# A change to a kernel

A Trainium2 kernel in raw Bass. Each change is traced through the code before it is run; then its result is given, and at the end why.

## The inputs

From the reference program:

~~~python
D_MODEL = 1024
BATCH = 1
SEQ = 512
DEPTH = 2
CHUNK = 64
N_A_LAYERS = DEPTH // 2
N_B_LAYERS = DEPTH - N_A_LAYERS
SSM_EXPAND = 2
D_INNER = SSM_EXPAND * D_MODEL
SSM_HEAD_DIM = 64
SSM_HEADS = D_INNER // SSM_HEAD_DIM
SSM_GROUPS = 8
SSM_HEADS_PER_GROUP = SSM_HEADS // SSM_GROUPS
D_STATE = 128
D_CONV = 4
CONV_DIM = D_INNER + 2 * SSM_GROUPS * D_STATE
D_IN_PROJ = 2 * D_INNER + 2 * SSM_GROUPS * D_STATE + SSM_HEADS
DT_MIN = 1e-3
DT_MAX = 1e-1
SB_HEADS = 16
SB_HEAD_DIM = D_MODEL // SB_HEADS
SB_WIDTH = SB_HEADS * SB_HEAD_DIM
Q_BLOCK = 128
D_FF = 4 * D_MODEL
DEEPNORM_ALPHA = (2 * DEPTH) ** 0.25
DEEPNORM_BETA = (8 * DEPTH) ** -0.25
LN_EPS = 1e-5
RMS_EPS = 1e-5
DEPTH_2 = 1
HEAD_DIM = 64
RWKV_HEADS = 8
RWKV_WIDTH = RWKV_HEADS * HEAD_DIM
ATT_HEADS = 8
ATT_WIDTH = ATT_HEADS * HEAD_DIM
IDX_HEADS = 8
IDX_DIM = 64
DECAY_RANK = 64
AAA_RANK = 64
GATE_RANK = 128
MAX_TOPK = 256
ROPE_THETA = 10000.0
D_FF_2 = ((8 * D_MODEL // 3 + 255) // 256) * 256
def setup_inputs(seed=0):
    out = dict(first_inputs(seed))
    for name, value in second_inputs(seed + 1).items():
        if name != "x":
            out[name + "_2"] = value
    return out
def setup_inputs(seed=0):
    import zlib
    import numpy as np
    out = dict(_drawn_inputs(seed))
    spreads = {}
    factors = {'ssm_conv_b': 2.854, 'k_k_2': 46.237, 'k_a_2': 2.833, 'lnx_g_2': 3.516, 'lnx_b_2': 24.234}
    for name, (base, spread) in spreads.items():
        noise = np.random.default_rng([zlib.crc32(name.encode()), seed]).standard_normal(out[name].shape)
        drawn = base * np.exp(spread * noise) if base else spread * noise
        out[name] = __import__('jax').numpy.asarray(drawn.astype(out[name].dtype))
    for name, factor in factors.items():
        out[name] = (out[name] * factor).astype(out[name].dtype)
    return out
~~~

## The kernel

This version passes the check below. Parts that the changes do not touch are left out, as marked.

~~~python
import itertools
import math
from contextlib import ExitStack
from dataclasses import dataclass
import numpy as np
import concourse.bass as bass
from concourse import mybir
F32 = mybir.dt.float32
F32R = mybir.dt.float32r
ALU = mybir.AluOpType
ACT = mybir.ActivationFunctionType
AX_X = mybir.AxisListType.X
P = 128
SEQ = 512
# ... lines 15 to 30 left out
SSM_HEADS = D_INNER // 64
SSM_GROUPS = 8
HPG = SSM_HEADS // SSM_GROUPS
# ... lines 34 to 43 left out
IDXW = 512 + 64 + 8
D_FF2 = 2816
TOPK = 128
NHEAD = 8
NHP = NHEAD // 2
DECAY_UNIT = math.exp(-0.5)
REMOVED = -3.0e38
FUTURE = -1.0e38
FAR = -1.0e30
ROWS = [("mu", RW_COLS // P), ("w0", 4), ("a0", 4), ("k_k", 4), ("k_a", 4), ("r_k", 4), ("lnx_g", 4), ("lnx_b", 4),
        ("conv_b", XBC_TILES), ("norm_w", X_TILES), ("norm1_g", KD), ("norm2_g", KD)]
def host_rope():
    half = HD // 2
    inv = (np.float32(1.0) / (np.float32(10000.0) ** (np.arange(half, dtype=np.float32) * np.float32(2.0) / np.float32(HD)))).astype(np.float32)
    ang = (np.arange(SEQ, dtype=np.float32)[:, None] * inv[None, :]).astype(np.float32)
    return np.concatenate([np.cos(ang), np.sin(ang)], axis=1).astype(np.float32)
class Split:
    def __init__(self, high, low):
        self.high, self.low = high, low
class Gemm:
    def __init__(self, kit, w, k_tiles, c0, cols, feature, k_from=0, banks=BANKS, apart=1, shift=0,
                 by_tile=False):
        self.kit, self.feature, self.banks, self.apart = kit, feature, banks, apart
# ... lines 67 to 83 left out
    def bank(self, n):
        return (self.tile0 - self.phase0 + n + self.shift) % self.banks * self.apart
    def tensor(self, pe, x, after=None, norm=None):
        kit = self.kit
        i, tile = self.chunk0, self.tile0
        for j, (n, blocks) in enumerate(self.parts):
# ... lines 90 to 97 left out
            for _ in self.part(pe, x, i, tile, n, blocks):
# ... lines 99 to 103 left out
    def part(self, pe, x, i, tile, n, blocks):
        kit = self.kit
        tiles, rows = -(-n // P) if self.feature else NT, min(P, n) if self.feature else P
        order = [(b, m) for m in range(tiles) for b in range(len(blocks))] if self.by_tile else \
            [(b, m) for b in range(len(blocks)) for m in range(tiles)]
        for b, m in order:
            k0, nk = blocks[b]
            w = kit.split_ring[(i + b) % SPLIT]
            t = tile + m
            if m == 0:
                pe.wait_ge(kit.chunk_split, i + b + 1)
            if b == 0 and t - self.phase0 >= self.banks:
                pe.wait_ge(kit.tile_free, t - self.banks + 1)
            out = kit.psum[0:rows, self.bank(t - self.tile0), 0:WIDE if self.feature else n]
            for k in range(nk):
                xk = x(k0 + k)
                pairs = ((w.high, xk.high), (w.low, xk.high), (w.high, xk.low))
                for q, (wp, xp) in enumerate(pairs):
                    first = b == 0 and k == 0 and q == 0
                    last = b == len(blocks) - 1 and k == nk - 1 and q == 2
                    if self.feature:
                        mm = pe.matmul(out, wp[:, k, m * P:m * P + rows], xp, start=first, stop=last)
                    else:
                        mm = pe.matmul(out, xp[:, m * P:(m + 1) * P], wp[:, k, 0:n], start=first, stop=last)
            if b == len(blocks) - 1:
                mm.then_inc(kit.tile_ready, 1)
            elif m == tiles - 1:
                mm.then_inc(kit.part_used, 1)
            yield
# ... lines 133 to 139 left out
        kit = self.kit
# ... lines 141 to 167 left out
    def halves(self, pe, x, n, blocks, norm):
        kit = self.kit
        half = SEQ // 2
        for s in range(2):
            norm.wait_read(pe, 2 * s + 1)
            cols = slice(s * half, (s + 1) * half)
            for b, (k0, nk) in enumerate(blocks):
# ... lines 175 to 178 left out
                for m in range(n // P):
# ... lines 180 to 183 left out
                    for k in range(nk):
                        xk = x(k0 + k)
                        for q, (wp, xp) in enumerate(((w.high, xk.high), (w.low, xk.high), (w.high, xk.low))):
                            first = b == 0 and k == 0 and q == 0
                            last = b == len(blocks) - 1 and k == nk - 1 and q == 2
                            mm = pe.matmul(out, wp[:, k, m * P:(m + 1) * P], xp[:, cols], start=first, stop=last,
                                           skip_group_check=True)
# ... lines 191 to 204 left out
class Project:
    def __init__(self, kit, w, k_tiles, k_from=0, by_column=None):
        self.kit, self.by_column = kit, by_column
# ... lines 208 to 228 left out
    def bank(self, i):
        return (self.tile0 - self.phase0 + i) % BANKS
    def products(self, pe, x, i, k0, nk, t, n, first, last):
        kit = self.kit
# ... lines 233 to 244 left out
    def tensor(self, pe, x, before=None, norm=None):
        kit = self.kit
# ... lines 247 to 298 left out
class Chain:
    def __init__(self, eng, sem):
        self.eng, self.sem, self.n = eng, sem, 0
    def __call__(self, ins):
        self.n += 1
        ins.then_inc(self.sem, 1)
        self.eng.wait_ge(self.sem, self.n)
    def mark(self, ins):
        self.n += 1
        ins.then_inc(self.sem, 1)
# ... lines 309 to 311 left out
class Kit:
# ... lines 313 to 315 left out
        self.psum = self.tensor_psum("psum", [P, BANKS, WIDE])
# ... lines 317 to 336 left out
    def split_chunks(self, pool, upto):
        for i in range(self.split_done, min(upto, len(self.chunks))):
            _, _, nk, _, n = self.chunks[i]
# ... lines 340 to 343 left out
            pool.tensor_scalar(part.high[:, 0:nk, 0:n], raw, 1.0, 0.0, ALU.mult, ALU.add).then_inc(self.high_made, 1)
            pool.wait_ge(self.high_made, i + 1)
            for k in range(nk):
                low = pool.tensor_tensor(part.low[:, k, 0:n], raw[:, k, :], part.high[:, k, 0:n].bitcast(F32), ALU.subtract)
            low.then_inc(self.chunk_split, 1)
# ... lines 349 to 355 left out
    def sem(self, name):
        return self.ctx.enter_context(self.nc.semaphore(name))
def over(ap, n):
    return ap.unsqueeze(len(ap.shape)).broadcast_to(list(ap.shape) + [n])
def across(ap, n):
    return ap.unsqueeze(1).broadcast_to([ap.shape[0], n, ap.shape[1]])
# ... lines 362 to 369 left out
class Norm:
    def __init__(self, kit, m, gemm, alpha, mode, eps, gain=None, final=None):
        self.kit, self.m, self.gemm, self.alpha, self.mode, self.gain = kit, m, gemm, alpha, mode, gain
# ... lines 373 to 386 left out
    def turn(self, pe, t):
        pe.wait_ge(self.s_norm, self.tok0 + t + 1)
        for j in range(2):
            bank = self.gemm.bank(2 * t + j)
# ... lines 391 to 398 left out
    def low_parts(self, dve, t):
        m = self.m
        for j in range(2):
            dve.wait_ge(self.s_high, self.turn0 + 2 * t + j + 1)
            ps = self.turned(t, j)
            high, low = (x[:, 4 * j:4 * j + 4, t * P:(t + 1) * P] for x in (m.xin.high, m.xin.low))
            if not self.rms:
                dve.tensor_tensor(low, ps, high.bitcast(F32), ALU.subtract).then_inc(self.s_tf, 1)
            else:
                for q in range(4):
                    ins = dve.scalar_tensor_tensor(out=low[:, q], in0=ps[:, q], scalar=m.col(self.gain, 4 * j + q),
                                                   in1=high[:, q].bitcast(F32), op0=ALU.mult, op1=ALU.subtract)
                ins.then_inc(self.s_tf, 1)
# ... lines 412 to 437 left out
    def vector(self, dve):
        m = self.m
        step = self.kit.vector_chain(dve)
        for t in range(NT):
# ... lines 442 to 445 left out
            if self.mode in ("ln", "ln+rms"):
# ... lines 447 to 449 left out
                ins = dve.scalar_tensor_tensor(out=ht, in0=ht, scalar=r, in1=m.rows[:, 1, :], op0=ALU.mult, op1=ALU.add)
                if self.both:
# ... lines 452 to 457 left out
                    ins = dve.tensor_scalar(m.unit[:, t, :], ht, r, None, ALU.mult)
            elif self.mode == "rms":
                r = self.inverse(dve, step, t, 0)
                ins = dve.tensor_scalar(m.unit[:, t, :], ht, r, None, ALU.mult)
            else:
                r = self.inverse(dve, step, t, 0)
                ins = dve.scalar_tensor_tensor(out=ht, in0=ht, scalar=r, in1=m.rows[:, 0, :], op0=ALU.mult, op1=ALU.mult)
            ins.then_inc(self.s_norm, 1)
# ... lines 466 to 469 left out
    def scalar(self, act):
# ... lines 471 to 482 left out
        def high(t):
            if self.final is not None:
                return
            for j in range(2):
# ... lines 487 to 489 left out
                if not self.rms:
                    ins = act.activation(dst, ps, ACT.Copy)
                else:
                    for q in range(4):
                        ins = act.activation(dst[:, q], ps[:, q], ACT.Copy, scale=m.col(self.gain, 4 * j + q))
                ins.then_inc(self.s_high, 1)
# ... lines 496 to 502 left out
    def rows(self, act, gain, bias=None):
        act.dma_start(self.m.rows[:, 0, :], gain.partition_broadcast(P)).then_inc(self.s_rows, 16)
        if bias is not None:
            act.dma_start(self.m.rows[:, 1, :], bias.partition_broadcast(P)).then_inc(self.s_rows, 16)
def project_norm(nc, kit, m, w, k_tiles, x, alpha, tag, gain=None, mode="ln", eps="ln", late=False):
# ... lines 508 to 521 left out
    kit.norm = norm
    return tensor, vector, scalar, gpsimd
def cut_pair_masks(kit, m, pool):
    cut = Chain(pool, m.pair_masks_cut)
# ... lines 526 to 529 left out
        part = m.pair_mask[:, n, :].rearrange("p (q h r) -> p q h r", h=2, r=b)[:, :, half, :]
        lo = 0 if n == 0 else b
        cut(pool.memset(part, 1.0))
        cut(pool.affine_select(out=part, in_=part, compare_op=ALU.is_ge, fill=0.0, base=-lo,
                               pattern=[[-2 * b, P // (2 * b)], [0, b]], channel_multiplier=1))
        cut(pool.affine_select(out=part, in_=part, compare_op=ALU.is_ge, fill=0.0, base=lo + b - 1,
                               pattern=[[2 * b, P // (2 * b)], [0, b]], channel_multiplier=-1))
# ... lines 537 to 539 left out
def mlp(nc, kit, m, w1, w2, tag, mode="ln", eps="ln", gain=None):
# ... lines 541 to 543 left out
    before = kit.norm
# ... lines 545 to 556 left out
    def scalar(act):
        norm.rows(act, *m.ln_rows[tag])
        for n in range(2 * HALF):
# ... lines 560 to 564 left out
            act.activation(m.relu_tmp[:, n % 2, :], ps, ACT.Relu).then_inc(kit.tile_free, 1)
# ... lines 566 to 568 left out
            act.activation(m.hid.high[:, n % HALF, :], m.relu_tmp[:, n % 2, :], ACT.Square).then_inc(s_high, 1)
        norm.scalar(act)
    def vector(dve):
        step = kit.vector_chain(dve)
        for q in range(2):
            for n in range(q * HALF, (q + 1) * HALF):
# ... lines 575 to 579 left out
                dve.tensor_tensor(m.hid.low[:, n % HALF, :], sq, m.hid.high[:, n % HALF, :].bitcast(F32), ALU.subtract)\
# ... lines 581 to 586 left out
    kit.norm = norm
    return tensor, vector, scalar, gpsimd
def load_parameters(m, a, sp):
    at = 0
    for name, n in ROWS:
        sp.dma_start(m.par_rows[at:at + n, 0, :], a[name].rearrange("(r c) -> r c", c=P)).then_inc(m.parameter_rows_landed, 16)
        at += n
# ... lines 594 to 607 stand in the diff
@dataclass
class Inlet:
    gemm: object
    first: int
    conv: object
# ... lines 613 to 616 left out
def mamba_in(nc, kit, m, a):
# ... lines 618 to 622 left out
    kit.phase_tile0 = kit.tiles
# ... lines 624 to 640 left out
    PARAMETERS, TURNED_DT, SUMS = 2 * NT + 1, 2 * NT + 2, 2 * NT + 3
    LANDED = 16 * (len(ROWS) + 4)
    nrow = sum(n for _, n in ROWS)
# ... lines 644 to 647 left out
    def conv(dve, n):
# ... lines 649 to 655 left out
        step(dve.tensor_scalar(acc, ps, w[3], m.col("conv_b", n), ALU.mult, ALU.add))
# ... lines 657 to 659 left out
        dve.scalar_tensor_tensor(out=acc[:, 3:], in0=ps[:, :SEQ - 3], scalar=w[0], in1=acc[:, 3:],
                                 op0=ALU.mult, op1=ALU.add).then_inc(kit.tile_free, 1)
# ... lines 662 to 674 left out
    def tensor(pe):
# ... lines 676 to 679 left out
        def turn_x(n):
            t, feats, _ = x_block(n)
# ... lines 682 to 700 left out
        def decay_sums():
            pe.wait_ge(s_dt, DA)
            pe.wait_ge(m.constants_cut, CONSTANT_STEPS)
# ... lines 704 to 737 left out
    def vector(dve):
# ... lines 739 to 748 left out
        def time_steps():
            dve.wait_ge(s_xt, TURNED_DT)
            dve.tensor_tensor(m.dt_raw[:, :, :], kit.psum[:, 7, 0:P].rearrange("p (c h) -> p c h", c=NT),
                              across(m.head_rows[:, 0, :], NT), ALU.add).then_inc(s_dt, 1)
# ... lines 753 to 756 left out
            step(dve.scalar_tensor_tensor(out=m.dt[:, :, :], in0=m.dt_raw[:, :, :], scalar=0.0, in1=m.dt_abs[:, :, :],
                                          op0=ALU.max, op1=ALU.add))
            twice = m.da_twice.rearrange("p c (q h) -> p c q h", q=2)
            step.mark(dve.scalar_tensor_tensor(out=twice[:, :, 0, :], in0=m.dt[:, :, :], scalar=-1.0,
                                               in1=across(m.head_rows[:, 1, :], NT), op0=ALU.mult, op1=ALU.mult))
            step(dve.scalar_tensor_tensor(out=twice[:, :, 1, :], in0=m.dt[:, :, :], scalar=-1.0,
                                          in1=across(m.head_rows[:, 1, :], NT), op0=ALU.mult, op1=ALU.mult))
            dve.engine_nop().then_inc(s_dt, 1)
            dve.wait_ge(s_exp, SUMS_READ)
            w = m.wend[:, :, :].rearrange("p a b -> p (a b)")
# ... lines 767 to 769 left out
            low = m.sums_r[SSM_HEADS:2 * SSM_HEADS, :]
            dve.tensor_tensor(low, kit.psum[SSM_HEADS:2 * SSM_HEADS, 6, :], low.bitcast(F32), ALU.subtract)\
# ... lines 772 to 775 left out
            dve.tensor_tensor(m.wend[:, :, :], m.wend[:, :, :], m.dt[:, :, :], ALU.mult)
        dve.wait_ge(s_sel, 1)
        ident = m.ident[0:2 * SSM_HEADS, 0:2 * SSM_HEADS]
        dve.tensor_reduce(m.head_of_group, ident.rearrange("p (q r) -> p r q", r=HPG), AX_X, ALU.add)
        step(dve.tensor_reduce(m.group_twice, ident.rearrange("p (q r) -> p q r", r=HPG), AX_X, ALU.add))
        dve.tensor_tensor(m.group_r, m.group_twice[:, 0:SSM_GROUPS], m.group_twice[:, SSM_GROUPS:2 * SSM_GROUPS], ALU.add)
# ... lines 782 to 792 left out
    def scalar(act):
        def turned(n):
# ... lines 795 to 797 left out
            act.activation(dst, kit.psum[:, BK + n % 2, :].rearrange("p (c d) -> p c d", c=NT), ACT.Copy).then_inc(s_tf, 1)
        def time_steps():
            act.wait_ge(s_par, LANDED)
            act.activation(m.head_rows[:, 1, :], m.head_rows[:, 1, :], ACT.Exp).then_inc(s_exp, 1)
            g0.wait_free(act, NT - 1)
            act.activation(m.dt_rows, gd.wait_tile(act, 0)[0:SSM_HEADS, :], ACT.Copy).then_inc(kit.tile_free, 1)
            act.wait_ge(s_dt, ABS)
            act.activation(m.dt_abs[:, :, :], m.dt_abs[:, :, :], ACT.Exp, scale=-1.0).then_inc(s_exp, 1)
            act.wait_ge(s_exp, 2)
# ... lines 807 to 813 stand in the diff
            act.wait_ge(s_dt, TO_END)
            act.activation(m.wend[:, :, :], m.wend[:, :, :], ACT.Exp).then_inc(s_exp, 1)
        for n in range(2 * NT):
            _, feats, cols = x_block(n)
            act.wait_ge(s_xt, n + 1)
            act.activation(m.xin.high[:, feats, cols], kit.psum[:, n % 4, :].rearrange("p (q c) -> p q c", q=4),
                           ACT.Copy).then_inc(s_xh, 1)
        act.wait_ge(s_xt, PARAMETERS)
        act.activation(m.par_cols[:, 0, 0:nrow], kit.psum[:, 7, 0:nrow], ACT.Copy)
        act.activation(m.par_cols[:, 1, :], kit.psum[:, 7, P:2 * P], ACT.Copy).then_inc(s_xh, 1)
# ... lines 824 to 831 left out
    def gpsimd(pool):
        base = Chain(pool, s_base)
        fills = [(m.ident, 0.0), (m.ones, 1.0), (m.upper, 1.0), (m.upper_strict, 1.0),
# ... lines 835 to 840 left out
        cut = Chain(pool, s_sel)
        cut.mark(pool.affine_select(out=m.ident[:, :], in_=m.ident[:, :], compare_op=ALU.not_equal, fill=1.0, base=0,
                                    pattern=[[-1, P]], channel_multiplier=1))
        cut.wait()
# ... lines 845 to 848 left out
class StateSpaceCore:
    PART = 2 * NT
    STEPS = NT * SSM_GROUPS
    GW = HPG * 64
    SUMS, DECAYS, OUTPUTS, TURNS = 1, 3, 5, 7
# ... lines 854 to 856 left out
    def __init__(self, nc, kit, m, a):
        self.kit, self.m, self.a = kit, m, a
        self.inlet = m.inlet
        self.g = Gemm(kit, a["w_in"], KD, 0, D_INNER, False, banks=NT, apart=2, shift=2)
        self.pieces = [2 + (i in self.LONGER) for i in range(self.STEPS)]
        assert self.AHEAD + sum(self.pieces) == 5 * 4 * NT
        self.over = []
        for j in range(SSM_GROUPS // 2):
# ... lines 865 to 870 stand in the diff
        self.s_xw = kit.sem("weighted_x_ready")
        self.s_skip = kit.sem("skip_term_ready")
        self.s_y = kit.sem("chunk_products_ready")
        self.s_new = kit.sem("chunk_state_added")
        self.s_fold = kit.sem("chunk_output_added")
# ... lines 876 to 891 left out
    def heads(self, g):
        return slice(g * HPG, (g + 1) * HPG)
# ... lines 894 to 896 left out
        kit, m = self.kit, self.m
# ... lines 898 to 903 left out
    def start(self, pe, t, n):
        if n == 0:
            self.g.wait_free(pe, self.g.count - NT + t)
        elif t == 0:
            pe.wait_ge(self.s_e, self.STEPS)
            pe.wait_ge(self.s_fold, self.STEPS)
# ... lines 910 to 917 left out
    def between(self, pe, n, b, t):
        left = [k for i in range(self.STEPS, self.STEPS + 2 * NT) for k in self.turns(i)]
# ... lines 920 to 923 left out
    def tensor(self, pe):
        kit, m = self.kit, self.m
# ... lines 926 to 928 left out
        def go_on(n):
            nonlocal done
            for _ in range(n):
# ... lines 932 to 934 left out
                done += 1
        def decays(i):
            c, g = self.split(i)
            if i == 0:
                pe.wait_ge(kit.tile_free, last.gemm.tile0)
# ... lines 940 to 950 stand in the diff
            if c == 0:
                pe.wait_ge(last.s_silu, X_TILES + SSM_GROUPS + g + 1)
            if i >= 1:
                pe.wait_ge(self.s_mix, i)
                pe.wait_ge(self.s_new, self.states(i))
            pe.matmul(kit.psum[:, self.SUMS, 0:P], m.bcF[:, g, blk], m.bcF[:, SSM_GROUPS + g, blk],
                      start=True, stop=True).then_inc(self.s_cb, 1)
        def outputs(i):
# ... lines 959 to 967 left out
            pe.wait_ge(self.s_mix, i + 1)
            if c < NT - 1:
                pe.matmul(kit.psum[:, self.SUMS, P:P + self.GW], m.bTok[:, c, g * P:(g + 1) * P], m.xw[:, i % 2, :],
                          start=True, stop=True)
            for r in range(HPG):
                mm = pe.matmul(yb[:, r * 64:(r + 1) * 64], m.decay[:, r, :], m.xdt[:, i % 2, r * 64:(r + 1) * 64],
# ... lines 974 to 986 stand in the diff
        def exp(i):
            c, g = self.split(i)
# ... lines 989 to 997 stand in the diff
                act.wait_ge(self.s_gated, n - NT + 1)
            act.activation(self.gate(n % NT), ps, ACT.Silu).then_inc(kit.tile_free, 1)
        def squares(j, t):
            act.wait_ge(self.s_gated, NT * j + t + 1)
            if t == 0 and j >= 1:
# ... lines 1003 to 1009 left out
        def inverse(j):
            r = m.gstd[:, :, 2 * j:2 * j + 2]
            act.wait_ge(self.s_ss, 2 * NT * (j + 1))
            act.activation(r, m.gss[:, :, 2 * j:2 * j + 2], ACT.Ln, bias=m.eps["rms"], scale=1.0 / self.GW).then_inc(self.s_rms, 1)
            act.wait_ge(self.s_rms, 2 * j + 1)
            act.activation(r, r, ACT.Exp, scale=-0.5).then_inc(self.s_rms, 1)
        def normalise(j):
            act.wait_ge(self.s_rms, 2 * j + 2)
            for t in range(NT):
                for g in (2 * j, 2 * j + 1):
                    act.activation(self.x(t, g), self.x(t, g), ACT.Copy, scale=m.gstd[:, t, g:g + 1]).then_inc(self.s_norm, 1)
        def high(k):
            act.wait_ge(self.s_tr, k + 1)
            act.activation(m.y_tile(k).high, kit.psum[:, self.TURNS, :], ACT.Copy, scale=m.col("norm_w", k))\
               .then_inc(self.s_yh, 1)
        for i in range(self.STEPS + 9):
            if i < self.STEPS:
                exp(i)
            if i == self.STEPS:
                act.wait_ge(self.s_y, self.STEPS)
# ... lines 1030 to 1046 left out
    def gpsimd(self, pool):
        kit, m = self.kit, self.m
        def weigh(i):
            c, g = self.split(i)
            x = self.by_head(self.x(c, g))
            if i >= 2:
                pool.wait_ge(self.s_y, i - 1)
            ins = pool.tensor_tensor(self.by_head(m.xdt[:, i % 2, :]), x, over(m.dt[:, c, self.heads(g)], 64), ALU.mult)
            if c < NT - 1:
                ins = pool.tensor_tensor(self.by_head(m.xw[:, i % 2, :]), x, over(m.wend[:, c, self.heads(g)], 64), ALU.mult)
            ins.then_inc(self.s_xw, 1)
# ... lines 1058 to 1064 left out
        for i in range(self.STEPS):
            weigh(i)
            skip(i)
            if i >= NT:
                kit.split_chunks(pool, self.g.chunk0 + 3 + (4 * (i - NT) + 2) // 7)
        kit.split_chunks(pool, self.g.last_chunk + SPLIT)
    def vector(self, dve):
# ... lines 1072 to 1081 stand in the diff
            yb, new = kit.psum[:, self.OUTPUTS, :], kit.psum[:, self.SUMS, P:P + self.GW]
            dve.wait_ge(self.s_y, i + 1)
            if c == 0:
                dve.tensor_copy(s, new).then_inc(self.s_new, 1)
            elif c < NT - 1:
                dve.wait_ge(self.s_new, self.states(i - 1))
                st(dve.tensor_tensor(self.by_head(s), self.by_head(s), over(m.eend[:, c, self.heads(g)], 64), ALU.mult))
                dve.tensor_tensor(s, s, new, ALU.add).then_inc(self.s_new, 1)
            dve.wait_ge(self.s_skip, i + 1)
            if c == 0:
                dve.tensor_tensor(y, y, yb[:, 0:self.GW], ALU.add).then_inc(self.s_fold, 1)
            else:
                st.mark(dve.tensor_tensor(y, y, yb[:, 0:self.GW], ALU.add))
                st(dve.tensor_tensor(self.by_head(m.ytmp), self.by_head(yb[:, self.GW:2 * self.GW]),
                                     over(m.ecs[:, c, self.heads(g)], 64), ALU.mult))
                dve.tensor_tensor(y, y, m.ytmp, ALU.add).then_inc(self.s_fold, 1)
# ... lines 1098 to 1102 left out
        def low(k):
            dve.wait_ge(self.s_yh, k + 1)
            dve.scalar_tensor_tensor(out=m.y_tile(k).low, in0=kit.psum[:, self.TURNS, :], scalar=m.col("norm_w", k),
# ... lines 1106 to 1108 left out
        for i in range(self.STEPS + 9):
            if 1 <= i <= self.STEPS:
                fold(i - 1)
            if i < self.STEPS:
# ... lines 1113 to 1119 left out
            for k in self.turns(i):
                low(k)
# ... lines 1122 to 1128 left out
    before = kit.norm
# ... lines 1130 to 1146 left out
def sb_attend(nc, kit, m, a):
# ... lines 1148 to 1160 left out
    SPANS = [(2, 896, 384, (2, 3)), (1, 512, 384, (1,)), (0, 0, 512, (0,))]
    NS = len(SPANS)
    def bank(h, b, q=None):
# ... lines 1164 to 1169 left out
    def own_queries(buf, h, n):
        _, c, w, blocks = SPANS[n]
# ... lines 1172 to 1231 left out
    def scalar(act):
# ... lines 1233 to 1238 left out
        def ln(h):
            for n, (bk, c, w, _) in enumerate(SPANS):
# ... lines 1241 to 1243 left out
                ins = act.activation(m.sp[:, h % 2, c:c + w], kit.psum[:, 3 * (h % 2) + bk, 0:w], ACT.Abs)
            ins.then_inc(s_soft, 1)
            act.wait_ge(s_soft, 3 * h + 1)
            t = m.sp[:, h % 2, :]
            act.activation(t, t, ACT.Exp, scale=-1.0).then_inc(s_soft, 1)
            act.wait_ge(s_soft, 3 * h + 2)
            act.activation(t, t, ACT.Ln, bias=m.one).then_inc(s_soft, 1)
# ... lines 1251 to 1253 left out
        for h in range(SB_HEADS + 2):
# ... lines 1255 to 1258 left out
            if h >= 3 and h % 2 == 1:
                p = (h - 3) // 2
                act.wait_ge(s_o, p + 1)
                act.activation(m.xin.high[:, p, :], kit.psum[:, 6 + p % 2, :], ACT.Copy).then_inc(s_oh, 1)
# ... lines 1263 to 1269 left out
    def vector(dve):
# ... lines 1271 to 1280 left out
        def cut(h, n, newer):
            dve.wait_ge(kit.vector_step, step.n - newer)
            own = own_queries(m.sp, h, n)
            dve.tensor_tensor(own, own, across(m.upper_strict[:, :], own.shape[1]), ALU.mult).then_inc(s_lo, 1)
        def low(p):
# ... lines 1286 to 1293 left out
    def gpsimd(pool):
        def sums(h):
# ... lines 1296 to 1304 left out
            pool.tensor_tensor(later(h, 0, 2 * P), packed(m.sp, h, 1, 2 * P), later(h, 1), ALU.add).then_inc(s_t, 1)
        sums(0)
        for h in range(SB_HEADS):
            if h + 1 < SB_HEADS:
                sums(h + 1)
            for n in range(NS):
                pool.wait_ge(s_w, NS * h + n + 1)
                for b in SPANS[n][3]:
                    w = weights(h, b)[:, 0:P]
                    ins = pool.affine_select(out=w, in_=w, compare_op=ALU.is_gt, fill=0.0, base=0, pattern=[[1, P]],
                                             channel_multiplier=-1)
            ins.then_inc(s_cut, 1)
# ... lines 1317 to 1330 left out
def second_front(nc, kit, m, a):
# ... lines 1332 to 1339 left out
    before = kit.norm
    WIDE_ROWS = [12, 13, 4, 5, 6, 7, 0, 1, 2, 3, 8, 9, 10, 11]
    STEPS = NT * NHEAD
# ... lines 1343 to 1387 left out
    def bias(t):
# ... lines 1389 to 1398 left out
    def tensor(pe):
# ... lines 1400 to 1410 left out
        def turn_index(t):
            pe.wait_ge(s_rot, t + 1)
            for j in range(2):
# ... lines 1414 to 1416 left out
                bank = 4 + n % 4
# ... lines 1418 to 1435 left out
        def turn_qk(t):
            if t == 0:
                pe.wait_ge(s_relu, STEPS)
# ... lines 1439 to 1448 left out
        def logits(p):
# ... lines 1450 to 1459 left out
            for s in range(2):
                pe.matmul(kit.psum[:, 4 + s, 0:n], m.ident_r[:, :], bias(t), start=False, stop=True).then_inc(s_lg, 1)
# ... lines 1462 to 1480 left out
        for _ in gj.stream(pe, m.x_tile):
# ... lines 1482 to 1526 left out
    def scalar(act):
        act.dma_start(m.rope[:, :, :], a["rope"].rearrange("(t p) c -> p t c", p=P)).then_inc(s_cs, 16)
        def take(g, n):
# ... lines 1530 to 1533 left out
            act.activation(dst, ps[:, 0:w], ACT.Copy).then_inc(kit.tile_free, 1)
        def copy_index(t):
            act.wait_ge(s_tr, 2 * t + 2)
            ps = kit.psum[:, 4 + (2 * t) % 4, :]
            act.activation(m.idxF[:, :, block(t)], ps.rearrange("p (q c) -> p q c", q=4), ACT.Copy).then_inc(s_tf, 1)
# ... lines 1539 to 1541 left out
            act.activation(m.kidx[64:P, block(t)], ps[64:P, P:2 * P], ACT.Copy).then_inc(s_tf, 1)
        def relu(i):
# ... lines 1544 to 1547 left out
            act.activation(m.relu[:, i % 2, 0:n], kit.psum[:, 4 + i % 4, 0:n], ACT.Relu).then_inc(s_relu, 1)
        def copy_qk(t):
            for j in range(2):
# ... lines 1551 to 1553 left out
                if j == 0:
                    act.activation(m.attq[:, :, block(t)], ps, ACT.Copy, scale=HD ** -0.5).then_inc(s_qf, 1)
                else:
                    act.activation(m.attk[:, :, block(t)], ps, ACT.Copy).then_inc(s_qf, 1)
        def own_part(n):
# ... lines 1559 to 1561 left out
            act.activation(m.rwF[:, f, :], ps, ACT.Copy, scale=m.rest_mu[:, f:f + 1]).then_inc(s_sh, 1)
# ... lines 1563 to 1569 left out
        def copy(i):
# ... lines 1571 to 1574 left out
            else:
                act.wait_ge(s_acc, STEPS)
            act.activation(m.probT[:, i % 2, 0:n], kit.psum[:, 6, 0:n], ACT.Copy).then_inc(s_tc, 1)
        def normalise(p):
            n = pair(p)[2]
            act.wait_ge(s_inv, p + 1)
            for s in range(2):
                x = m.prob[:, (2 * p + s) % 4, 0:n]
                act.activation(x, x, ACT.Copy, scale=m.prec[:, s, :]).then_inc(s_sc, 1)
        def sparse_out(p):
            t, hp, n = pair(p)
            act.wait_ge(s_o, p + 1)
            act.activation(m.ybF[:, hp, block(t)], kit.psum[:, 7, 0:P], ACT.Copy).then_inc(s_yc, 1)
        for n in range(gi.count):
            take(gi, n)
        act.activation(m.kidx[0:NARROW, :], gj.wait_tile(act, 0)[0:NARROW, :], ACT.Copy).then_inc(kit.tile_free, 1)
        act.wait_ge(s_tr, 1)
        act.activation(m.idxTok[:, :, ATT:IDXW], kit.psum[:, 5, 0:NT * NARROW].rearrange("p (t c) -> p t c", t=NT),
                       ACT.Copy).then_inc(s_tf, 1)
# ... lines 1594 to 1638 left out
        for t in range(NHP):
            act.wait_ge(s_ds, t + 1)
            e, cs, prev = m.eF[t], m.cs[t], m.sg[:, t, :]
# ... lines 1642 to 1662 left out
    def vector(dve):
# ... lines 1664 to 1754 left out
        for t in range(NHP):
# ... lines 1756 to 1759 left out
            cs, sg = m.cs[t], m.sg[:, t, :]
# ... lines 1761 to 1781 left out
def rwkv_scan(nc, kit, m, a):
# ... lines 1783 to 1803 left out
    s_y = kit.sem("recurrent_out_ready")
# ... lines 1805 to 1851 left out
    def tensor(pe):
# ... lines 1853 to 1975 left out
        def outputs(c):
            d = c % 2
            for q in range(NHP):
                for g in range(2):
                    pe.matmul(quad(7)[rows(g), q], m.SA[:, head(2 * q + g)], m.br[d][:, g, q, :], start=True, stop=False,
                              skip_group_check=True)
# ... lines 1982 to 2042 left out
    def scalar(act):
        def copies(c):
            d = c % 2
            if c >= 2:
                act.wait_ge(s_y, c - 1)
            for n, dst in enumerate((m.kapC, m.betC, m.gamC, m.vC)):
                act.wait_ge(s_tt, 4 * c + n + 1)
                act.activation(dst[d][:, :], kit.psum[:, 4 + n, :], ACT.Copy).then_inc(s_tr, 1)
        def far(c):
            act.wait_ge(s_ne, 2 * c + 2)
            for g in range(2):
                ins = act.activation(groups(m.farL[c % 2][rows(1)])[:, g], far_half(g), ACT.Copy)
            ins.then_inc(s_fc, 1)
        def level_u(c, lv):
            s = c % 2
            act.wait_ge(s_u[s], product(c, lv))
            act.activation(groups(m.U[s]), level_part(c, 0), ACT.Copy).then_inc(s_uc[s], 1)
        def level_y(c, lv):
            s = c % 2
            act.wait_ge(s_yt[s], version(c, lv))
            act.activation(groups(m.Yc[s]), level_part(c, 256), ACT.Copy).then_inc(s_yu[s], 1)
        def diagonal(c):
# ... lines 2065 to 2069 left out
            for h in range(2):
                ins = act.activation(full[rows(h), :, rows(h)], m.Xc[s][rows(h)], ACT.Copy)
            ins.then_inc(s_xf, 1)
        def mixes(c):
            act.wait_ge(s_z, 3 * c + 1)
            act.activation(m.D[:, :], kit.psum[:, 7, :], ACT.Copy).then_inc(s_sa, 1)
            act.wait_ge(s_z, 3 * c + 2)
            act.activation(m.WT, quad(4), ACT.Copy).then_inc(s_sa, 1)
        def corrections(c):
            act.wait_ge(s_z, 3 * c + 3)
            sa = m.SA[:, :].rearrange("p (q g d) -> p q g d", g=2, d=64)
            for g in range(2):
                ins = act.activation(sa[:, :, g, :], kit.psum[:, 5 + g, 0:NHP * 64].rearrange("p (q d) -> p q d", d=64),
                                     ACT.Copy, scale=-1.0)
            ins.then_inc(s_sa, 1)
        def outputs(c):
            act.wait_ge(s_y, c + 1)
            act.activation(m.yaF[:, :, block(c)], quad(7), ACT.Copy).then_inc(s_yc, 1)
# ... lines 2088 to 2124 left out
    def gpsimd(pool):
# ... lines 2126 to 2133 left out
        cut = Chain(pool, s_z0)
# ... lines 2135 to 2148 left out
    def vector(dve):
# ... lines 2150 to 2163 left out
        def pairs(c, n):
            d = c % 2
            dve.wait_ge(s_pr, 3 * c + n + 1)
            if c >= 2 and n == 0:
                dve.wait_ge(s_y, c - 1)
            dst = (m.gk, m.br, m.gr)[n][d]
            cut = m.upper_strict if n == 0 else m.upper
            for g in range(2):
                dve.tensor_tensor(dst[:, g], quad(PAIR_BANKS[n][g]), across(cut[:, :], NHP), ALU.mult).then_inc(s_pm, 1)
# ... lines 2173 to 2183 left out
        def new_state(c):
# ... lines 2185 to 2187 left out
            if c > 0:
                ins = dve.tensor_tensor(s, old, new, ALU.add)
            else:
                ins = dve.tensor_copy(s, new)
            ins.then_inc(s_st, 1)
# ... lines 2193 to 2218 left out
def finish_merge(nc, kit, m, a):
# ... lines 2220 to 2246 left out
    SUMS, BONUS, SQUARES, GATE, SPREAD = (NHP * n for n in range(5))
    def bank(n):
        return kit.psum[:, 5 + n % 3, :]
    def tensor(pe):
# ... lines 2251 to 2254 left out
        def sums(t):
            if t >= 3:
                pe.wait_ge(s_cen, t - 2)
            pe.matmul(bank(t), m.halves[:, :], m.yaF[:, t, :], start=True, stop=True).then_inc(s_fp, 1)
# ... lines 2259 to 2263 left out
        for t in range(NHP):
# ... lines 2265 to 2269 left out
            pe.matmul(bank(4 + t), m.halves[:, :], m.bonus[:, t, :], start=True, stop=True).then_inc(s_fp, 1)
# ... lines 2271 to 2276 left out
        for t in range(NHP):
# ... lines 2278 to 2281 left out
            pe.matmul(bank(8 + t), m.g_up[:, t * P:(t + 1) * P], m.rwF[:, 13, :], start=True, stop=True).then_inc(s_fp, 1)
# ... lines 2283 to 2303 left out
    def scalar(act):
# ... lines 2305 to 2317 left out
        for t in range(NHP):
            act.wait_ge(s_fp, GATE + t + 1)
            act.activation(m.outgateF[:, t, :], bank(8 + t), ACT.Copy).then_inc(s_gr, 1)
            gate(0, t)
        for t in range(NHP):
            act.wait_ge(s_bv, t + 1)
            act.activation(m.bonus[:, t, :], m.bonus[:, t, :], ACT.Identity, bias=m.col("lnx_b", t)).then_inc(s_bb, 1)
        for t in range(NHP):
            act.activation(m.ybR.high[:, t, :], m.ybF[:, t, :], ACT.Copy).then_inc(s_ybh, 1)
        for t in range(NHP):
            act.wait_ge(s_done, t + 1)
            act.activation(m.yaR.high[:, t, :], m.yaF[:, t, :], ACT.Copy).then_inc(s_yah, 1)
        for n in range(4, 8):
            gate(0, n)
        for j in range(PARTS):
# ... lines 2333 to 2335 left out
            for n in range(4):
                act.wait_ge(s_sum, 4 * j + n + 1)
                act.activation(m.mergedR.high[:, 4 * j + n, :], m.gate_a[:, n, :], ACT.Copy).then_inc(s_high, 1)
    def vector(dve):
# ... lines 2340 to 2344 left out
        for t in range(NHP):
            dve.wait_ge(s_fp, SUMS + t + 1)
            y = m.yaF[:, t, :]
            dve.scalar_tensor_tensor(out=y, in0=bank(t), scalar=-1.0 / HD, in1=y, op0=ALU.mult, op1=ALU.add).then_inc(s_cen, 1)
            dve.scalar_tensor_tensor(out=m.bonus[:, t, :], in0=m.rwF[:, t, :], scalar=m.col("r_k", t),
                                     in1=m.rwF[:, 4 + t, :], op0=ALU.mult, op1=ALU.mult).then_inc(s_bo, 1)
        for t in range(NHP):
            dve.wait_ge(s_fp, BONUS + t + 1)
            dve.tensor_tensor(m.bonus[:, t, :], m.rwF[:, 8 + t, :], bank(4 + t), ALU.mult).then_inc(s_bv, 1)
# ... lines 2354 to 2359 left out
        for t in range(NHP):
            y = m.yaF[:, t, :]
            dve.wait_ge(s_fp, SPREAD + t + 1)
            dve.tensor_tensor(y, y, bank(12 + t), ALU.mult).then_inc(s_nr, 1)
# ... lines 2364 to 2370 left out
            dve.tensor_tensor(m.yaR.low[:, t, :], y, m.yaR.high[:, t, :].bitcast(F32), ALU.subtract).then_inc(s_yal, 1)
# ... lines 2372 to 2374 left out
        for j, (ga, gb, ya, yb) in enumerate(plan):
# ... lines 2376 to 2381 left out
            for n in range(4):
                dve.tensor_tensor(m.gate_a[:, n, :], m.gate_a[:, n, :], m.gate_b[:, n, :], ALU.add).then_inc(s_sum, 1)
# ... lines 2384 to 2390 left out
def ffn(nc, kit, m, a, final):
# ... lines 2392 to 2401 left out
    before = kit.norm
# ... lines 2403 to 2433 left out
    def vector(dve):
        n = 0
        for q, sub in enumerate(plan):
            for gg, gu in sub:
# ... lines 2438 to 2444 left out
                for i in range(gu.count):
                    dve.wait_ge(s_high, n + i + 1)
                    k = n + i - HALF[q]
                    dve.tensor_tensor(m.hid.low[:, k, :], m.gate_a[:, (n + i) % 4, :],
                                      m.hid.high[:, k, :].bitcast(F32), ALU.subtract).then_inc(s_hid, 1)
# ... lines 2450 to 2456 left out
HID = 16
BIG = 20768
class Memory:
    def __init__(self, kit):
# ... lines 2461 to 2464 left out
        self.ident, self.ones, self.upper, self.upper_strict, self.halves, self.neg_ones, self.neg_lower = \
            (consts[:, n] for n in range(7))
        self.ident_r = kit.tensor_sb("exact_identity", [P, P], F32R)[:, :]
        masks_at = kit.nc.sbuf_base
        self.pair_mask = self.own(kit, "pair_masks", 8, P)
        early = kit.nc.alloc_sbuf_tensor_at("decay_sums_by_head", [P, 2, HPG, P], F32R, offset=masks_at)
        self.head_of_group = kit.tensor_sb("head_of_group", [P, HPG])[0:2 * SSM_HEADS, :]
# ... lines 2472 to 2494 left out
        hid = kit.nc.alloc_sbuf_tensor_at("hidden_split", [P, 2, HID, SEQ], F32R, offset=big_at)
        self.hid = Split(hid[:, 0], hid[:, 1])
        self.col0, at = {}, 0
        for name, n in ROWS:
            self.col0[name] = at
            at += n
        self.rest_mu = self.par_cols[:, 0, at:at + RW_COLS // P]
        self.spare = kit.nc.alloc_sbuf_tensor_at("recurrent_second_set", [P, SPARE], F32,
                                                 offset=kit.split_at)
# ... lines 2504 to 2510 stand in the diff
        self.dt_rows = self.part(b, 14 * SEQ, SEQ)[0:SSM_HEADS, :]
        pairs = 2 * SSM_HEADS
# ... lines 2513 to 2519 stand in the diff
        self.xw = self.part(b, 9216, 2, HPG * 64)
        self.xT_tok = self.part(b, BIG - 8192, NT, D_INNER)
        self.y = self.xT_tok
        self.bTok = self.h
        self.state = self.part(r, 0, 2, HPG * 64)
# ... lines 2525 to 2553 left out
        self.bias_r = self.hid.low[:, 0:3, :].rearrange("p a b -> p (a b)")
# ... lines 2555 to 2563 left out
        self.cs = [self.part(mem, at, SEQ) for mem, at in ((s, 0), (s, 512), (b, 19456), (b, 19968))]
# ... lines 2565 to 2596 left out
    def part(self, mem, at, *dims):
        ap = mem[:, at:at + int(np.prod(dims))]
        names = "abcd"[:len(dims)]
        if len(dims) == 1:
            return ap
        return ap.rearrange(f"p ({' '.join(names)}) -> p {' '.join(names)}", **dict(zip(names, dims)))
    def col(self, name, k):
        return self.par_cols[:, 0, self.col0[name] + k:self.col0[name] + k + 1]
def build(nc, a, out):
    with ExitStack() as ctx:
        kit = Kit(nc, ctx)
# ... lines 2608 to 2653 left out
        def _(sp):
# ... lines 2655 to 2670 left out
        def _(pe):
            run(pe, 0)
        @block.vector
        def _(dve):
            run(dve, 1)
        @block.scalar
        def _(act):
            run(act, 2)
        @block.gpsimd
        def _(pool):
# ... lines 2681 to 2713 left out
~~~

## The check

Each version is built for the chip and then run in the instruction-level simulator with its race detector on. The run must end, and the outputs must be finite and agree with the reference within bounds. A version can fail by a data race, a semaphore race, a deadlock, NaN or inf, wrong values, a read of memory that it has not written, or a refusal by the build. The simulator fills memory that was never written with NaN and refuses most reads of bytes that still belong to an earlier tile. The race detector takes semaphore waits and drains, with what follows from them, as order. Queue order serves between TensorE's matmuls and transposes, except in the row-tile case below; on another engine it does not order a compute instruction's write after an earlier compute instruction's read, whatever the distance. It also counts as data races, when nothing orders them, two engines on one PSUM bank and 32-partition quadrant, reads included; two matmuls from different row tiles of one tiling mode into one bank and quadrant; and two Pool instructions in which different Q7 cores both read or both write the same 16 partitions, the cores being counted from each operand's start partition. A wait on an engine's compute instruction covers its earlier compute instructions. Most reads of SBUF or PSUM bytes last written under another tensor's name are refused, padding included.

## Change 1, to the kernel above

~~~diff
--- before.py
+++ after.py
@@ -594,14 +594,13 @@
     sp.dma_start(m.par_rows[:, 1, :], a["conv_w"].rearrange("j (r c) -> (j r) c", c=P)).then_inc(m.parameter_rows_landed, 16)
     for n, ap in enumerate((a["dt_bias"], a["a_log"], a["ssm_d"])):
         sp.dma_start(m.head_rows[:, n, :], ap.partition_broadcast(P)).then_inc(m.parameter_rows_landed, 16)
-CONSTANT_STEPS = 7
+CONSTANT_STEPS = 6
 def more_constants(kit, m, pool):
     cut = Chain(pool, m.constants_cut)
     for t, sign, b in ((m.upper, 1, 0), (m.upper_strict, 1, -1), (m.neg_lower, -1, 0)):
         cut.mark(pool.affine_select(out=t[:, :], in_=t[:, :], compare_op=ALU.is_ge, fill=0.0, base=b,
                                     pattern=[[sign, P]], channel_multiplier=-sign))
     cut(pool.tensor_scalar(m.ident_r, m.ident, 1.0, 0.0, ALU.mult, ALU.add))
-    cut(pool.tensor_scalar(m.past_r, m.upper, -FAR, FAR, ALU.mult, ALU.add))
     cut(pool.memset(m.halves[0:64, 0:64], 1.0))
     cut(pool.memset(m.halves[64:P, 64:P], 1.0))
     assert cut.n == CONSTANT_STEPS
@@ -807,7 +806,7 @@
             act.activation(m.dt_abs[:, :, :], m.dt_abs[:, :, :], ACT.Ln, bias=m.one).then_inc(s_exp, 1)
             act.wait_ge(s_xt, SUMS)
             cs, end = kit.psum[:, 7, 0:P], kit.psum[:, 7, P:2 * P]
-            act.activation(m.ncs[:, :, :].rearrange("p a b -> p (a b)"), cs, ACT.Copy, scale=-1.0)
+            act.activation(m.cs_cols[:, :, :].rearrange("p a b -> p (a b)"), cs, ACT.Copy)
             act.activation(m.ecs[:, :, :].rearrange("p a b -> p (a b)"), cs, ACT.Exp)
             act.activation(m.eend[:, :, :].rearrange("p a b -> p (a b)"), end, ACT.Exp).then_inc(s_exp, 1)
             act.activation(m.sums_r, kit.psum[0:2 * SSM_HEADS, 6, :], ACT.Copy).then_inc(s_exp, 1)
@@ -865,6 +864,7 @@
             at = [i for i in range(self.STEPS) if self.AHEAD + sum(self.pieces[:i + 1]) >= 4 * NT * (j + 2)]
             self.over.append(at[0])
         self.s_dec = kit.sem("decay_exponents_ready")
+        self.s_fall = kit.sem("decay_fall_ready")
         self.s_e = kit.sem("decay_matrix_ready")
         self.s_cb = kit.sem("cb_ready")
         self.s_mix = kit.sem("mix_matrix_ready")
@@ -940,11 +940,9 @@
             if i >= 1:
                 pe.wait_ge(self.s_e, i)
             bank = kit.psum[:, self.DECAYS, :]
-            pe.matmul(bank.rearrange("p (h l) -> p h l", h=HPG), m.ident_r[:, :], across(m.past_r[:, :], HPG),
-                      start=True, stop=True, skip_group_check=True)
             sums = m.sums_by_head[c // 2][:, c % 2].rearrange("p r l -> p (r l)")
             pe.matmul(bank, m.group_r[:, g:g + 1].broadcast_to([2 * SSM_HEADS, P]), sums,
-                      start=False, stop=True, skip_group_check=True).then_inc(self.s_dec, 1)
+                      start=True, stop=True).then_inc(self.s_dec, 1)
         def products(i):
             c, g = self.split(i)
             blk = slice(c * P, (c + 1) * P)
@@ -974,13 +972,15 @@
                                start=True, stop=True)
             mm.then_inc(self.s_y, 1)
         go_on(self.AHEAD)
+        decays(0)
         for i in range(self.STEPS):
-            decays(i)
             go_on(1)
             products(i)
             for k in self.turns(i):
                 self.turn(pe, k)
             go_on(self.pieces[i] - 1)
+            if i + 1 < self.STEPS:
+                decays(i + 1)
             outputs(i)
     def scalar(self, act):
         kit, m = self.kit, self.m
@@ -989,9 +989,14 @@
             act.wait_ge(self.s_dec, i + 1)
             for r in range(HPG):
                 h = g * HPG + r
-                ins = act.activation(m.decay[:, r, :], kit.psum[:, self.DECAYS, r * P:(r + 1) * P], ACT.Exp,
-                                     bias=m.ncs[:, c, h:h + 1])
-            ins.then_inc(self.s_e, 1)
+                fall = kit.psum[:, self.DECAYS, r * P:(r + 1) * P]
+                ins = act.activation(fall, fall, ACT.Relu, bias=m.cs_cols[:, c, h:h + 1], scale=-1.0)
+            ins.then_inc(self.s_fall, 1)
+            act.wait_ge(self.s_fall, i + 1)
+            if i >= 1:
+                act.wait_ge(self.s_y, i)
+            act.activation(m.decay[:, :, :].rearrange("p r l -> p (r l)"), kit.psum[:, self.DECAYS, :], ACT.Exp, scale=-1.0)\
+               .then_inc(self.s_e, 1)
         def silu(n):
             ps = self.g.wait_tile(act, n)
             if n >= NT:
@@ -1072,10 +1077,10 @@
         kit, m = self.kit, self.m
         st = kit.vector_chain(dve)
         def mix(i):
+            dve.wait_ge(self.s_cb, i + 1)
+            st(dve.tensor_tensor(m.past_cb, kit.psum[:, self.SUMS, 0:P], m.upper, ALU.mult))
             dve.wait_ge(self.s_e, i + 1)
-            dve.wait_ge(self.s_cb, i + 1)
-            dve.tensor_tensor(m.decay[:, :, :], m.decay[:, :, :], across(kit.psum[:, self.SUMS, 0:P], HPG), ALU.mult)\
-               .then_inc(self.s_mix, 1)
+            dve.tensor_tensor(m.decay[:, :, :], m.decay[:, :, :], across(m.past_cb, HPG), ALU.mult).then_inc(self.s_mix, 1)
         def fold(i):
             c, g = self.split(i)
             y, s = self.x(c, g), m.state[:, g % 2, :]
@@ -2504,7 +2509,7 @@
         b, r, s = self.big, self.rows_mem, self.small
         self.par_rows = self.part(b, 0, 2, P)
         self.da_twice = self.part(r, 0, NT, 2 * SSM_HEADS)
-        self.dt_raw, self.dt_abs, self.dt, _, self.ncs, self.ecs, self.eend, self.wend = \
+        self.dt_raw, self.dt_abs, self.dt, _, self.cs_cols, self.ecs, self.eend, self.wend = \
             (self.part(s, n * P, NT, SSM_HEADS) for n in range(8))
         self.ytmp = self.part(s, 0, HPG * 64)
         self.bcF = self.part(b, 0, 2 * SSM_GROUPS, SEQ)
@@ -2513,7 +2518,7 @@
         self.sums_r = self.hid.high[0:pairs, 15, :]
         self.sums_by_head = [early[0:pairs], self.hid.low[0:pairs, 6:8, :].rearrange("p a b -> p (a b)")
                              .rearrange("p (c r l) -> p c r l", c=2, r=HPG)]
-        self.past_r = self.hid.low[:, 8, 0:P]
+        self.past_cb = self.part(b, 12288, P)
         self.xring = self.part(b, 8192, 8, SEQ)
         self.decay = self.part(b, 8192, HPG, P)
         self.xdt = self.part(b, 8704, 2, HPG * 64)
~~~

### Trace

1. Hunks in order.
   - `CONSTANT_STEPS` goes 7→6, and the Pool op writing `m.past_r` goes.
   - ACT writes `m.cs_cols` = +cs from bank 7, in place of `m.ncs` = −cs.
   - New semaphore `s_fall`.
   - `decays`: the mask matmul into bank 3 goes; the remaining matmul has `start=True, stop=True`.
   - PE loop: `decays(0)` stands before the loop, and `decays(i + 1)` before `outputs(i)`.
   - `exp`: four Relu in place in bank 3, `s_fall`, a wait on `s_y`, one Exp of 512 columns into `m.decay`.
   - `mix`: bank 1 columns 0:128 × `m.upper` → `m.past_cb`, then `m.decay` × `past_cb`.
   - Memory: `ncs` is renamed `cs_cols`; `past_r` is replaced by `past_cb` at big column 12288, 128 columns.

2. Constant count. Three marks, `ident_r`, and two `halves` memsets make 6, so `assert cut.n == CONSTANT_STEPS` holds. `ident_r` still waits after itself, and its count covers the marks. The visible waiter uses the name: `pe.wait_ge(m.constants_cut, CONSTANT_STEPS)`. The removed op takes with it only its own wait, which guarded `past_r`.

3. Arithmetic. The matmul of `group_r[:, g]` with the sums leaves cs_l of head r on every partition m. The old mask was 0 where `upper` is 1 and −1e30 elsewhere, so the old result was exp(cs_l − cs_m) for l ≥ m. Now `fall` = Relu(−cs_l + cs_m). Since `da_twice` is −dt·exp(a_log), cs falls with l, so for l ≥ m the fall is non-negative and exp(−fall) is the same value. For l < m the Relu gives 0 and Exp gives 1. `upper` in `past_cb` then makes the product 0. No large exponent arises, so no inf.

4. Bank 3 on PE and ACT. HPG is 32/8 = 4, so 4·128 = 512 fp32 fill one bank. Does one matmul with `start=True` suffice? It covers every column on 128 partitions and overwrites, so what Relu left in the bank is not added. ScalarE may write PSUM in 4-byte types, as the Trainium skill's PSUM page states, and the destination is the fp32 `kit.psum`. Relu's bias is a [P,1] fp32 column and its scale an immediate, both legal.

5. Relu to Exp on ACT. Queue order alone would not make the write visible, but the last Relu increments `s_fall` and `act.wait_ge(self.s_fall, i + 1)` follows. That wait covers the three earlier Relus too.
   - i = 0: `s_fall` is 1.
   - i = 16: 17.
   - i = 31: 32.

   Only ACT increments it, once a step.

6. Reuse of bank 3 by PE. `decays(i + 1)` has `pe.wait_ge(self.s_e, i)` with i replaced by i+1, so it needs `s_e` ≥ i+1, which the Exp of step i raises after its last read. For i+1 = 1 it needs 1; for 31 it needs 31. The later projection in `start` waits for `s_e` = 32. The banks `g` uses are 0, 2, 4, 6, clear of 3.

7. Overwriting `m.decay`. `decays(i + 1)` now precedes `outputs(i)`, so `s_dec` no longer implies that `outputs(i)` has read `m.decay`. Can Exp of step 1 overwrite step 0's matrix? `act.wait_ge(self.s_y, i)` at i = 1 needs `s_y` = 1, set by the last matmul of `outputs(0)`. Matmuls complete in program order, so all four reads are done. For i = 31, `s_y` ≥ 31 means `outputs(30)` is done. `outputs(30)` itself waited for `s_mix` 31, so DVE's write is behind it as well.

8. Deadlock. PE at trip i stops in `decays(i + 1)` for `s_e` = i+1. That Exp needs `s_dec` = i+1 (issued a trip earlier) and `s_y` = i (`outputs(i - 1)`, also earlier on PE). `outputs(i)` already needed `s_mix` = i+1, which needs `s_e` = i+1, so moving the wait ahead of it adds no new requirement. On DVE, `mix(i)` needs `s_cb` = i+1 from `products(i)`, which precedes `decays(i + 1)`. ACT's new wait is no stricter than before: formerly `s_dec` i+1 itself came after `outputs(i - 1)`. Trip 0: `decays(0)`, `products(0)`, `decays(1)` waits for Exp 0, which waits for no `s_y`. Trip 31 issues no further `decays`, giving 32 in all. The hidden parts of ACT's loop are not guessed at.

9. `past_cb` on DVE. RAW: `st(...)` increments and waits before the multiply. WAR: `mix(i + 1)` writes it after `mix(i)` read it, and DVE queue order does not settle this. The write waits for `s_cb` = i+2; that matmul follows PE's `pe.wait_ge(self.s_mix, i)` in `products(i + 1)`, needing `s_mix` = i+1, which the reading instruction raised. The order is therefore carried by semaphores.

10. Bank 1. DVE reads columns 0:128 after `s_cb` = i+1. The next PE write there is the state matmul in `outputs(i)`, behind `s_mix` = i+1, and that second multiply follows the completed read through `st`. The earlier state write of `outputs(i - 1)` precedes `products(i)` on PE. The tensor op has one PSUM input and one SBUF input, which is legal; both start at partition 0.

11. Bytes of `past_cb`. `hid.low[:, 8]` is 8192 + 8·512 = 12288 in the same memory, so `past_cb` takes the columns `past_r` held. `xring` ends at 12288 and `sums_by_head[1]` covers 11264–12288. `past_cb` ends at 12416 and `xT_tok` begins at 20768 − 8192 = 12576. It is written and read under the name of `big`, so the name check holds. The old tenant had to survive from startup to the last `decays`, so a visible neighbour could not have used it in between. A later writer gated only by `s_e` could meet `mix(31)`, but none is printed.

12. `m.upper` on DVE. Pool cut it early; PE waited for all constants in `decay_sums`, and `s_cb` comes from PE later, so the order reaches DVE. `cs_cols` uses slot 4 of `small`, as `ncs` did, and its first writer is ACT before the sums' `s_exp`. Whether lines 767 to 769 use `m.ncs` is not visible; a leftover name would stop the build.

13. Weighing. No printed line yields a race, hang or wrong value. The riskiest new access is Exp into `m.decay` with `decays` issued early, closed by `act.wait_ge(self.s_y, i)`. Residual doubt lies in hidden users of `ncs` and of column 12288. The forecast is a pass.

Verdict before the run: it passes the check (chance of passing: 88 in 100).

### Result

The version passed the check. It also gave the right result on a Trainium2 chip.

## Why change 1 passed

A near version produced NaN or inf:

~~~text
NonfiniteError: dt.float32@psum_set+1792:[[4096, 128], [1, 128]]_acted has 23 nonfinite elements, 0.140380859375%
~~~

From that version to this one (the hunks that bear on the fault; 4 others are left out):

~~~diff
--- before.py
+++ after.py
@@ -51,5 +51,4 @@
 FUTURE = -1.0e38
 FAR = -1.0e30
-LARGEST = 3.0e38
 ROWS = [("mu", RW_COLS // P), ("w0", 4), ("a0", 4), ("k_k", 4), ("k_a", 4), ("r_k", 4), ("lnx_g", 4), ("lnx_b", 4),
         ("conv_b", XBC_TILES), ("norm_w", X_TILES), ("norm1_g", KD), ("norm2_g", KD)]
@@ -808,5 +807,5 @@
             act.wait_ge(s_xt, SUMS)
             cs, end = kit.psum[:, 7, 0:P], kit.psum[:, 7, P:2 * P]
-            act.activation(m.ncs[:, :, :].rearrange("p a b -> p (a b)"), cs, ACT.Copy, scale=-1.0)
+            act.activation(m.cs_cols[:, :, :].rearrange("p a b -> p (a b)"), cs, ACT.Copy)
             act.activation(m.ecs[:, :, :].rearrange("p a b -> p (a b)"), cs, ACT.Exp)
             act.activation(m.eend[:, :, :].rearrange("p a b -> p (a b)"), end, ACT.Exp).then_inc(s_exp, 1)
@@ -988,7 +990,12 @@
             for r in range(HPG):
                 h = g * HPG + r
-                ins = act.activation(m.decay[:, r, :], kit.psum[:, self.DECAYS, r * P:(r + 1) * P], ACT.Exp,
-                                     bias=m.ncs[:, c, h:h + 1])
-            ins.then_inc(self.s_e, 1)
+                fall = kit.psum[:, self.DECAYS, r * P:(r + 1) * P]
+                ins = act.activation(fall, fall, ACT.Relu, bias=m.cs_cols[:, c, h:h + 1], scale=-1.0)
+            ins.then_inc(self.s_fall, 1)
+            act.wait_ge(self.s_fall, i + 1)
+            if i >= 1:
+                act.wait_ge(self.s_y, i)
+            act.activation(m.decay[:, :, :].rearrange("p r l -> p (r l)"), kit.psum[:, self.DECAYS, :], ACT.Exp, scale=-1.0)\
+               .then_inc(self.s_e, 1)
         def silu(n):
             ps = self.g.wait_tile(act, n)
@@ -1074,6 +1081,5 @@
             st(dve.tensor_tensor(m.past_cb, kit.psum[:, self.SUMS, 0:P], m.upper, ALU.mult))
             dve.wait_ge(self.s_e, i + 1)
-            dve.scalar_tensor_tensor(out=m.decay[:, :, :], in0=m.decay[:, :, :], scalar=LARGEST, in1=across(m.past_cb, HPG),
-                                     op0=ALU.min, op1=ALU.mult).then_inc(self.s_mix, 1)
+            dve.tensor_tensor(m.decay[:, :, :], m.decay[:, :, :], across(m.past_cb, HPG), ALU.mult).then_inc(self.s_mix, 1)
         def fold(i):
             c, g = self.split(i)
~~~

Dropping the mask matmul means the exponent cs_l − cs_m is formed for every pair. cs falls with l, since `da_twice` is dt times −1 times the exponentiated `a_log`, so wherever l < m the exponent is positive and may be large. The line that keeps it finite is `act.activation(fall, fall, ACT.Relu, bias=m.cs_cols[:, c, h:h + 1], scale=-1.0)`: those entries become 0, `ACT.Exp` with `scale=-1.0` gives at most 1, and `m.upper` in `m.past_cb` then zeroes the product.

The near version exponentiated first, with `bias=m.ncs[...]`, and clipped afterwards on DVE with `scalar=LARGEST` and `ALU.min`. Its message fits that line: offset 1792 is 3·512 + 256, so bank `DECAYS`, r = 2, and 23 of 128·128 elements is 0.14038%. The `_acted` suffix likely names the activation's result, already non-finite before `ALU.min` could run.

The rule is the code's arithmetic plus the check's ban on inf along the way. No chip run of the near version is shown.

With `decays(i + 1)` issued early, `act.wait_ge(self.s_y, i)` holds back the Exp that overwrites `m.decay`.

The trace in hindsight. The forecast was right. Step 3 decided it: Relu before Exp, "No large exponent arises, so no inf". Step 7 rightly closed the moved overwrite of `m.decay`.

One false step. Step 10 says "The next PE write there is the state matmul in `outputs(i)`"; that holds only under `if c < NT - 1`, so in the last chunk (c = 3), for i < 31, the next write to bank 1 that is printed is the one in `products(i + 1)`, held by `pe.wait_ge(self.s_mix, i)`, which there needs i + 1. The conclusion stands.

Steps 8, 11 and 12 rested partly on left-out lines; the result settles the doubts about a leftover `m.ncs` and a hidden user of column 12288.

To carry over. When a mask applied before an exponential is moved to after it, check the exponent's sign on the masked entries: they must be bounded before the Exp, because a later min or multiply comes after the inf exists.
